# A change to a kernel

A Trainium2 kernel in Tile. Each change is traced through the code before it is run; then its result is given, and at the end why.

## The inputs

From the reference program:

~~~python
D_MODEL = 1024
BATCH = 1
SEQ = 128
DEPTH = 4
DEC_BATCH = 1
DEC_SEQ = 512
PAST_LEN = 128
GRID_W = 64
N_MIXERS = 4
N_FNET = (DEPTH + 3) // 4
N_ATTN = (DEPTH + 2) // 4
N_POOL = (DEPTH + 1) // 4
N_GMLP = DEPTH // 4
N_GROUPS = 4
GROUP_W = D_MODEL // N_GROUPS
HEAD_DIM = 128
N_Q_HEADS = D_MODEL // HEAD_DIM
N_KV_HEADS = 2
Q_PER_KV = N_Q_HEADS // N_KV_HEADS
Q_W = N_Q_HEADS * HEAD_DIM
KV_W = N_KV_HEADS * HEAD_DIM
QKV_W = Q_W + 2 * KV_W
Q_BLOCK = 128
ROPE_THETA = 10000.0
POOL_HALF = (1, 2, 4, 8)
CHUNK = 128
GMLP_W = 2 * D_MODEL
GMLP_GROUPS = 4
GMLP_GW = GMLP_W // GMLP_GROUPS
D_FF = ((8 * D_MODEL // 3 + 127) // 128) * 128
ALPHA = (2 * DEPTH) ** 0.25
BETA = (8 * DEPTH) ** -0.25
LN_EPS = 1e-6
kernel_name = "hybrid_diffusion_prefix_trunk_step"
F32 = jnp.float32
~~~

The reference program's inputs, by name, type and shape:

~~~text
x_prompt: float32 [1, 128, 1024]
x_sample: float32 [1, 512, 1024]
cache_k: float32 [1, 1, 128, 2, 128]
cache_v: float32 [1, 1, 128, 2, 128]
c: float32 [1, 1024]
c_ctx: float32 [1024]
w_mod: float32 [4, 1024, 6144]
b_mod: float32 [4, 6144]
ln_g: float32 [4, 2, 1024]
ln_b: float32 [4, 2, 1024]
ffn_w_up: float32 [4, 1024, 5632]
ffn_conv_w: float32 [4, 3, 2816]
ffn_conv_b: float32 [4, 2816]
ffn_w_down: float32 [4, 2816, 1024]
fnet_w_o: float32 [1, 1024, 1024]
attn_w_qkv: float32 [1, 1024, 1536]
attn_q_norm: float32 [1, 128]
attn_k_norm: float32 [1, 128]
attn_w_o: float32 [1, 1024, 1024]
pool_w: float32 [1, 4, 256, 256]
pool_scale: float32 [1, 1024]
gmlp_w_in: float32 [1, 1024, 4096]
gmlp_b_in: float32 [1, 4096]
gmlp_ln_g: float32 [1, 2048]
gmlp_ln_b: float32 [1, 2048]
gmlp_w_s: float32 [1, 4, 128, 128]
gmlp_b_s: float32 [1, 4, 128]
gmlp_w_o: float32 [1, 2048, 1024]
~~~

## The kernel

This version passes the check below. Parts that the changes do not touch are left out, as marked.

~~~python
import math
import types
from contextlib import ExitStack
import numpy as np
import concourse.bass as bass
import concourse.tile as tile
from concourse import mybir
F32 = mybir.dt.float32
F32R = mybir.dt.float32r
AF = mybir.ActivationFunctionType
ALU = mybir.AluOpType
AX = mybir.AxisListType
D = 1024
NK = 8
TS = 512
TP = 128
T = TS + TP
DEPTH = 4
DFF = 2816
NJ = DFF // 128
ALPHA = (2 * DEPTH) ** 0.25
EPS = 1e-6
EPS_POST = EPS / (ALPHA * ALPHA)
NQ = 8
NKV = 2
POOL_HALF = (1, 2, 4, 8)
NGRP = 4
GMW = 2 * D
HALVES = ((0, 256), (256, 640), (0, 384), (384, 640))
HW = 384
SEGS = (((0, 256, 0),), ((256, 512, 0), (512, 640, 1)), ((0, 384, 0),), ((384, 512, 0), (512, 640, 1)))
FFN_CHUNKS = ((0, 7), (7, 14), (14, 22))
SKEW = 7
HOLD = 0
KEEP = 4
PE_SUMS = False
MOD32 = (2, 0)
MODP = (1, 3)
HSKEW = 10
LAG = 2
VSKEW = 2
NORM_ACT = 0
BAND_RANGE = ((0, 136), (120, 264), (248, 392), (376, 512), (512, 640))
BAND_KIND = (0, 1, 1, 2, 3)
LNT = 7
BG = 1.0
LN_A = (1, 4, 3, 2, 1, 5, 4)
LN_B = (1, 9, 0, 0, 0, 0, 1, 9)
LN_P = (1, 1) + 20 * (2,)
V_LNG = 0
V_LNB = V_LNG + DEPTH * 2 * NK
V_BMOD = V_LNB + DEPTH * 2 * NK
V_CW = V_BMOD + DEPTH * 48
V_CB = V_CW + DEPTH * 3 * NJ
V_PS = V_CB + DEPTH * NJ
V_BU = V_PS + NK
V_QG = V_BU + 16
V_KG = V_QG + 1
V_C = V_KG + 1
V_CC = V_C + NK
V_GG = V_CC + NK
V_GB = V_GG + 16
V_N = V_GB + 16
def steps(g, n):
    for _ in range(n):
        next(g, None)
class Kern:
    def __init__(self, ctx, tc, a, upto=None, dbg=None):
        self.tc, self.nc, self.a = tc, tc.nc, a
        self.upto, self.dbg = upto, dbg
        self.n = 0
        P = lambda name, bufs, **kw: ctx.enter_context(tc.tile_pool(name=name, bufs=bufs, **kw))
        self.cp = P("cp", 1)
        self.actp = P("actp", 16)
        self.hlp = P("hlp", 6)
        self.rawp = P("rawp", 4)
        self.tmpp = P("tmpp", 5)
        self.smp = P("smp", 2)
        PS = bass.MemoryType.PSUM
        self.mmp = P("mmp", 4, space=PS)
        self.bcp = P("bcp", 3, space=PS)
        self.stp = P("stp", 1, space=PS)
    def nm(self, s):
        self.n += 1
        return f"{s}{self.n}"
    def act(self, shape=(128, 2, T), dt=F32R):
        return self.actp.tile(list(shape), dt, tag="act", name=self.nm("act"))
    def tmp(self, shape, dt=F32):
        return self.tmpp.tile(list(shape), dt, tag="tmp", name=self.nm("tmp"))
    def raw(self, shape):
        return self.rawp.tile(list(shape), F32, tag="raw", name=self.nm("raw"))
    def small(self, tag, shape, bufs=2):
        return self.smp.tile(list(shape), F32, tag=tag, name=self.nm(tag), bufs=bufs)
    def mm(self, shape=(128, 512)):
        return self.mmp.tile(list(shape), F32, tag="mm", name=self.nm("mm"))
    def bc(self, shape=(128, 512)):
        return self.bcp.tile(list(shape), F32, tag="bc", name=self.nm("bc"))
    def st(self, shape):
        return self.stp.tile(list(shape), F32, tag="st", name=self.nm("st"))
    def load(self, dst, src):
        self.nc.sync.dma_start(dst, src)
    def unit(self, src, shape, e=None):
        nc = self.nc
        r = self.raw(shape)
        self.load(r, src)
        hl = self.hlp.tile([128, 2] + list(shape[1:]), F32R, tag="hl", name=self.nm("hl"))
        nc.scalar.copy(hl[:, 0], r)
        (e or nc.vector).tensor_sub(hl[:, 1], r, hl[:, 0])
        return hl
    def split(self, dst, src):
        self.nc.scalar.copy(dst[:, 0], src)
        self.nc.vector.tensor_sub(dst[:, 1], src, dst[:, 0])
    def mm3(self, out, lhs, rhs, start, stop):
        t = self.nc.tensor
        t.matmul(out, lhs[0], rhs[0], start=start, stop=False)
        t.matmul(out, lhs[0], rhs[1], start=False, stop=False)
        t.matmul(out, lhs[1], rhs[0], start=False, stop=stop)
    def vec(self, col, n=1):
        return self.vecs[:, col:col + n]
    def consts(self):
        nc, a = self.nc, self.a
        cp = self.cp
        self.vecs = cp.tile([128, V_N], F32, name="vecs")
        self.load(self.vecs, a["vecs"])
        idt = self.raw([128, 128])
        self.load(idt, a["ident"])
        self.identr = cp.tile([128, 128], F32R, name="identr")
        nc.scalar.copy(self.identr, idt)
        self.ident = self.identr[:, :].bitcast(F32)
        self.onesD = cp.tile([128, 1], F32, name="onesD")
        nc.vector.memset(self.onesD, 1.0 / D)
        self.onesH = cp.tile([128, 1], F32, name="onesH")
        nc.vector.memset(self.onesH, 1.0 / 128)
        self.mhalf = cp.tile([128, 8], F32, name="mhalf")
        nc.vector.memset(self.mhalf, -0.5)
        self.x = cp.tile([128, NK, T], F32, name="x")
        self.cond = cp.tile([128, NK, 2], F32, name="cond")
        nc.scalar.activation(self.cond[:, :, 0], self.vec(V_C, NK), AF.Silu)
        nc.scalar.activation(self.cond[:, :, 1], self.vec(V_CC, NK), AF.Silu)
        self.condr = cp.tile([128, NK, 4], F32R, name="condr")
        nc.scalar.copy(self.condr[:, :, 0:2], self.cond)
        nc.vector.tensor_sub(self.condr[:, :, 2:4], self.cond, self.condr[:, :, 0:2])
        self.sel = cp.tile([4, 2], F32, name="sel")
        nc.vector.tensor_add(self.sel, self.ident[0:4, 0:2], self.ident[0:4, 2:4])
        self.cbc = cp.tile([128, 2, D], F32, name="cbc")
        self.aps = [cp.tile([128, T + 3], F32, name=f"ap{i}") for i in range(2)]
        self.bgq, self.bgf = [], 0.0
        self.mod = [cp.tile([128, 6, NK, 2], F32, name=f"mod{i}") for i in range(DEPTH)]
    def cond_rows(self):
        nc = self.nc
        for g in range(2):
            for i in range(2):
                ps = self.mm()
                for k in range(4):
                    nc.tensor.matmul(ps[:, 128 * k:128 * k + 128], self.cond[:, 4 * i + k, g:g + 1].to_broadcast([128, 128]),
                                     self.ident, start=True, stop=True)
                nc.scalar.copy(self.cbc[:, g, 512 * i:512 * i + 512], ps)
    def mod_post(self, L, ft, n, ps):
        nc = self.nc
        ch, kt = divmod(ft, NK)
        dst = self.mod[L][:, ch, kt:kt + n, :]
        nc.vector.tensor_tensor(out=dst, in0=ps, in1=self.vec(V_BMOD + 48 * L + ft, n).unsqueeze(2)
                                .to_broadcast([128, n, 2]), op=ALU.add)
        if ch in (1, 4):
            nc.vector.tensor_scalar(out=dst, in0=dst, scalar1=1.0, scalar2=None, op0=ALU.add)
        elif ch in (2, 5):
            nc.vector.tensor_scalar(out=dst, in0=dst, scalar1=1.0 / ALPHA, scalar2=None, op0=ALU.mult)
    def mod_mv(self, fb, pool=()):
        nc = self.nc
        ps = self.st([4, 512])
        for i in range(4):
            if fb in MOD32:
                u = self.raw_unit(self.a["wmod0"][fb, i], [128, 2, 512])
                for k in range(2):
                    nc.tensor.matmul(ps[0:2, :], self.cond[:, 2 * i + k, :], u[:, k], start=(i == 0 and k == 0),
                                     stop=(i == 3 and k == 1))
                if i < 3:
                    yield
                continue
            u = self.unit(self.a["wmod0"][fb, i], [128, 2, 512], nc.gpsimd if i in pool else None)
            for k in range(2):
                for p in range(2):
                    nc.tensor.matmul(ps, self.condr[:, 2 * i + k, :], u[:, p, k], start=(i == 0 and k == 0 and p == 0),
                                     stop=(i == 3 and k == 1 and p == 1))
            if i < 3:
                yield
        n = 2 if fb in MOD32 else 4
        sb = self.tmp([4, 512])
        nc.vector.tensor_copy(sb[0:n, :], ps[0:n, :])
        pt = self.bc([128, 4, 2])
        for i in range(4):
            nc.tensor.matmul(pt[:, i, :], sb[0:n, 128 * i:128 * i + 128], self.ident[0:2, 0:2] if n == 2 else self.sel,
                             start=True, stop=True)
        self.mod_post(0, 4 * fb, 4, pt)
        yield
    def mod_dve(self, L, f0, f1):
        nc = self.nc
        acc = self.small("macc", [128, 16, 2, 2], bufs=1)[:, 0:f1 - f0]
        for f in range(f0, f1):
            r = self.raw([128, D])
            self.load(r, self.a["wmod"][L - 1, f] if L else self.a["wmodg"][f - 40])
            for i in range(2):
                sl = slice(512 * i, 512 * i + 512)
                for g in range(2):
                    nc.vector.scalar_tensor_tensor(out=self.bc(), in0=r[:, sl], scalar=1.0, in1=self.cbc[:, g, sl],
                                                   op0=ALU.mult, op1=ALU.mult, accum_out=acc[:, f - f0, g, i:i + 1])
                yield
        nc.vector.tensor_add(acc[:, :, :, 0], acc[:, :, :, 0], acc[:, :, :, 1])
        for f in range(f0, f1, NK):
            self.mod_post(L, f, NK, acc[:, f - f0:f - f0 + NK, :, 0])
    def bg(self, n):
        self.bgf += n
        n = int(self.bgf)
        self.bgf -= n
        while n > 0 and self.bgq:
            try:
                next(self.bgq[0])
                n -= 1
            except StopIteration:
                self.bgq.pop(0)
    def bg_all(self):
        while self.bgq:
            self.bg(100)
    def m(self, L, ch, kt, g):
        return self.mod[L][:, ch, kt, g:g + 1]
    def sums_new(self, half, pe=False):
        w = HALVES[half][1] - HALVES[half][0]
        S = types.SimpleNamespace(first=None, last=None, pool=True, st=None, nt=w // 128, n=0)
        if pe:
            S.st = self.mm([128, 2, 3])
        elif w <= 256:
            t = self.tmp([128, 2, w])
            S.s = (t[:, 0], t[:, 1])
        else:
            S.s = (self.tmp([128, w]), self.tmp([128, w]))
        return S
    def sums_mm(self, S, q, x, n=None):
        for t in range(S.nt):
            self.nc.tensor.matmul(S.st[:, q, t:t + 1], x[:, 128 * t:128 * t + 128], self.onesD,
                                  start=n is None or n + q + t == 0, stop=n is None or (n, q, t) == (NK - 1, 1, S.nt - 1))
    def sums_add(self, S, z, t=None, scale=None, bias=None, pool=True):
        nc = self.nc
        src, kw = (z, {}) if t is None else (t, dict(scale=scale, bias=bias))
        n, S.n = S.n, S.n + 1
        if n == 0 and S.st is None:
            nc.scalar.activation(S.s[1], src, AF.Square, **kw)
            S.first, S.pool = z, pool
            return
        sq = self.small("lnt", [128, z.shape[1]], LNT)
        nc.scalar.activation(sq, src, AF.Square, **kw)
        if S.st is not None:
            self.sums_mm(S, 0, z, n)
            self.sums_mm(S, 1, sq, n)
            return
        nc.gpsimd.tensor_add(S.s[0], z, S.s[0] if n > 1 else S.first)
        self.sums_end(S)
        S.last = sq
    def sums_end(self, S):
        if S.last is not None:
            (self.nc.gpsimd if S.pool else self.nc.vector).tensor_add(S.s[1], S.s[1], S.last)
            S.last = None
    def ln_stats(self, S, half, eps):
        nc, v = self.nc, self.nc.vector
        a, b = HALVES[half]
        st = S.st
        if st is None:
            S.pool = False
            self.sums_end(S)
            S.st = st = self.st([128, 2, 3])
            for q in range(2):
                self.sums_mm(S, q, S.s[q])
        cv = self.small("lnv", [128, 2, 3])
        w = self.small("lnw", [128, 3])
        n = slice(0, S.nt)
        v.tensor_copy(cv[:, 0, n], st[:, 0, n])
        nc.scalar.activation(w[:, n], st[:, 0, n], AF.Square)
        v.tensor_sub(w[:, n], st[:, 1, n], w[:, n])
        v.tensor_scalar(out=w[:, n], in0=w[:, n], scalar1=0.0, scalar2=eps, op0=ALU.max, op1=ALU.add)
        nc.gpsimd.tensor_tensor(out=cv[:, 1, n], in0=w[:, n], in1=self.mhalf[:, n], op=ALU.pow)
        yield
        out = []
        for i in range(2):
            if b - a > 256:
                ps = self.bc()
            elif i == 0:
                both = self.bc()
                ps = both[:, 0:256]
            else:
                ps = both[:, 256:512]
            for t in range(S.nt):
                nc.tensor.matmul(ps[:, 128 * t:128 * t + 128], cv[:, i, t:t + 1].to_broadcast([128, 128]), self.ident,
                                 start=True, stop=True)
            out.append(ps[:, 0:b - a])
        yield out
    def ln1(self, MU, R, L, which, half, k, S=None):
        nc = self.nc
        a, b = HALVES[half]
        z = self.x[:, k, a:b]
        scale = self.vec(V_LNG + 16 * L + 8 * which + k)
        bias = self.vec(V_LNB + 16 * L + 8 * which + k)
        t = self.small("lnt", [128, b - a], LNT)
        nc.vector.tensor_sub(t, z, MU)
        nc.vector.tensor_mul(t, t, R)
        nc.scalar.activation(z, t, AF.Identity, scale=scale, bias=bias)
        if S is not None:
            self.sums_add(S, z, t, scale, bias, pool=False)
    def ln2(self, MU, R, L, ch, half, k, box):
        nc = self.nc
        a, b = HALVES[half]
        t = self.small("lnt", [128, b - a], LNT)
        nc.vector.tensor_sub(t, self.x[:, k, a:b], MU)
        nc.vector.tensor_mul(t, t, R)
        hf = box.get("hf")
        if hf is not None:
            dst = hf[k // 2][:, k % 2, a:b]
        elif half == 0:
            dst = box["h32"][:, k, :]
        else:
            dst = t
        for s0, s1, g in SEGS[half]:
            sl = slice(s0 - a, s1 - a)
            nc.scalar.activation(dst[:, sl], t[:, sl], AF.Identity, scale=self.m(L, ch + 1, k, g), bias=self.m(L, ch, k, g))
        if half == 1 and hf is None:
            h = box["h"][k]
            nc.scalar.copy(h[:, 0, a:b], t)
            (nc.gpsimd if k % 2 else nc.vector).tensor_sub(h[:, 1, a:b], t, h[:, 0, a:b])
    def late(self, box):
        a, b = HALVES[0]
        for k in range(NK):
            self.split(box["h"][k][:, :, a:b], box["h32"][:, k, :])
    def evac(self, ps, L, ch, m, half, gate=None):
        nc = self.nc
        a, _ = HALVES[half]
        for s0, s1, g in SEGS[half]:
            sc = self.m(L, ch, m, g) if gate is None else gate[:, m, g:g + 1]
            nc.vector.scalar_tensor_tensor(out=self.x[:, m, s0:s1], in0=ps[:, s0 - a:s1 - a], scalar=sc,
                                           in1=self.x[:, m, s0:s1], op0=ALU.mult, op1=ALU.add)
    def project(self, gs, units, L, ch, after, fill=None, halves=(0, 1)):
        ws = {}
        for half in halves:
            S = self.sums_new(half)
            first = half == halves[0]
            a, b = HALVES[half]
            for m in (range(NK) if first else range(NK - 1, -1, -1)):
                if first or m < NK - KEEP:
                    ws[m] = units(m)
                ps = self.mm([128, b - a])
                n = len(gs)
                for i in range(n):
                    self.mm3(ps, ws[m](i), (gs[i][:, 0, a:b], gs[i][:, 1, a:b]), i == 0, i == n - 1)
                if first and fill is not None:
                    fill()
                self.evac(ps, L, ch, m, half)
                self.sums_add(S, self.x[:, m, a:b])
                if not first:
                    i = NK - 1 - m
                    steps(ln, LN_A[i] if i < len(LN_A) else 0)
            if first:
                ln = after(half, S)
        steps(ln, 99)
        after(half, S)
    def new_h(self):
        return [self.act() for _ in range(NK)]
    def up_mm(self, hs, w, half):
        a, b = HALVES[half]
        ps = self.mm([128, b - a])
        for k in range(NK):
            self.mm3(ps, (w[:, 0, k], w[:, 1, k]), (hs[k][:, 0, a:b], hs[k][:, 1, a:b]), k == 0, k == NK - 1)
        return ps
    def up_mm32(self, h32, w):
        a, b = HALVES[0]
        ps = self.mm([128, b - a])
        for k in range(NK):
            self.nc.tensor.matmul(ps, w[:, k, :], h32[:, k, :], start=k == 0, stop=k == NK - 1)
        return ps
    def raw_unit(self, src, shape=(128, NK, 128)):
        r = self.raw(shape)
        self.load(r, src)
        return r
    def ffn_a(self, ap, ps, half):
        nc = self.nc
        if half == 0:
            nc.scalar.copy(ap[:, 1:257], ps)
        else:
            nc.scalar.copy(ap[:, 257:513], ps[:, 0:256])
            nc.scalar.copy(ap[:, 514:642], ps[:, 256:384])
    def ffn_g(self, L, j, ap, bA, bB):
        nc = self.nc
        cw = lambda i: self.vec(V_CW + (3 * L + i) * NJ + j)
        c = self.tmp([128, T])
        segs = ((slice(0, 512), 0), (slice(512, 640), 513))
        for sl, o in segs:
            n = sl.stop - sl.start
            nc.scalar.activation(c[:, sl], ap[:, o:o + n], AF.Identity, scale=cw(0), bias=self.vec(V_CB + L * NJ + j))
            for i in (1, 2):
                nc.vector.scalar_tensor_tensor(out=c[:, sl], in0=ap[:, o + i:o + i + n], scalar=cw(i), in1=c[:, sl],
                                               op0=ALU.mult, op1=ALU.add)
        nc.scalar.activation(c, c, AF.Gelu_apprx_tanh)
        g = self.tmp([128, T])
        nc.vector.tensor_mul(g[:, 0:256], c[:, 0:256], bA)
        nc.vector.tensor_mul(g[:, 256:640], c[:, 256:640], bB)
        o = self.act()
        self.split(o, g)
        return o
    def pads(self):
        for ap in self.aps:
            for c in (0, 513, 642):
                self.nc.gpsimd.memset(ap[:, c:c + 1], 0.0)
    def ffn_pre(self, L, box):
        nc, a = self.nc, self.a
        self.pads()
        box["held"], box["kept"] = [], {}
        for j in range(SKEW):
            t = self.act([128, 2, 256], F32)
            if j == SKEW - HOLD:
                self.late(box)
            for q in range(2):
                if j < SKEW - HOLD:
                    ps = self.up_mm32(box["h32"], self.raw_unit(a["wup"][L, 2 * j + q]))
                else:
                    w = box["kept"][j, q] = self.unit(a["wup"][L, 2 * j + q], [128, NK, 128])
                    ps = self.up_mm(box["h"], w, 0)
                nc.scalar.copy(t[:, q], ps)
                yield
            box["held"].append(t)
        if HOLD == 0:
            self.late(box)
    def ffn(self, L, box, side, after):
        nc, a = self.nc, self.a
        hs, held = box["h"], box["held"]
        gs = {}
        def wu(i):
            return self.unit(a["wup"][L, i], [128, NK, 128])
        def skew():
            for j in range(SKEW - 1, -1, -1):
                t = held[j]
                wa, wb = [box["kept"][j, q] if j >= SKEW - HOLD else wu(2 * j + q) for q in range(2)]
                ap = self.aps[j % 2]
                self.ffn_a(ap, t[:, 0], 0)
                self.ffn_a(ap, self.up_mm(hs, wa, 1), 1)
                self.bg(1)
                bB = self.up_mm(hs, wb, 1)
                self.bg(1)
                gs[j] = self.ffn_g(L, j, ap, t[:, 1], bB)
        def up(j):
            wa, wb = wu(2 * j), wu(2 * j + 1)
            ap = self.aps[j % 2]
            self.ffn_a(ap, self.up_mm(hs, wa, 0), 0)
            self.bg(BG)
            self.ffn_a(ap, self.up_mm(hs, wa, 1), 1)
            self.bg(BG)
            bA = self.up_mm(hs, wb, 0)
            self.bg(BG)
            bB = self.up_mm(hs, wb, 1)
            self.bg(BG)
            gs[j] = self.ffn_g(L, j, ap, bA, bB)
        def down_unit(k0, k1):
            def f(m):
                w = self.unit(a["wdn"][L, m, :, k0:k1, :], [128, k1 - k0, 128])
                return lambda i: (w[:, 0, i], w[:, 1, i])
            return f
        def down(k0, k1, last):
            us = down_unit(k0, k1)
            g = [gs[j] for j in range(k0, k1)]
            if last:
                self.project(g, us, L, 5, after, halves=(2, 3) if L in (1, 3) else (0, 1))
                return
            for m in range(NK):
                w = us(m)
                for half in range(2):
                    x0, x1 = HALVES[half]
                    ps = self.mm([128, x1 - x0])
                    for i in range(k1 - k0):
                        self.mm3(ps, w(i), (g[i][:, 0, x0:x1], g[i][:, 1, x0:x1]), i == 0, i == k1 - k0 - 1)
                    self.evac(ps, L, 5, m, half)
                    self.bg(BG)
        if L == 0:
            self.bgq.append(self.mod_dve(0, 40, 48))
        pend = None
        for ci, (k0, k1) in enumerate(FFN_CHUNKS):
            if ci == 0:
                skew()
            for j in range(max(k0, SKEW), k1):
                up(j)
                side(j)
                if pend is not None and j == k0:
                    down(*pend, False)
                    pend = None
            pend = (k0, k1)
        self.bg_all()
        down(*pend, True)
    def boundary(self, L, which, box, pre=None):
        def ln(half, S):
            st = self.ln_stats(S, half, EPS_POST)
            next(st)
            yield
            MU, R = next(st)
            yield
            if L == DEPTH - 1 and which == 1:
                a, b = HALVES[half]
                for k in range(NK):
                    self.ln1(MU, R, L, which, half, k)
                    self.load(self.a["y"][:, k, a:b], self.x[:, k, a:b])
                    yield
                return
            nL, ch = (L, 3) if which == 0 else (L + 1, 0)
            if half in (0, 2):
                if which == 1 and nL == 2:
                    box["hf"] = [self.act([128, 2, T], F32) for _ in range(NK // 2)]
                else:
                    box["h"] = self.new_h()
                    box["h32"] = self.hlp.tile([128, NK, 256], F32, tag="hl", name=self.nm("h32"))
            S = self.sums_new(half, PE_SUMS and (L, which) in ((1, 1), (2, 0)))
            for k in range(NK):
                self.ln1(MU, R, L, which, half, k, S)
                yield
            st = self.ln_stats(S, half, EPS)
            next(st)
            yield
            MU, R = next(st)
            yield
            for k in range(NK):
                self.ln2(MU, R, nL, ch, half, k, box)
                yield
        def after(half, S):
            g = ln(half, S)
            if half in (0, 2):
                return g
            for i, _ in enumerate(pre(box) if pre is not None else ()):
                sched = LN_P if half == 3 else LN_B
                steps(g, sched[i] if i < len(sched) else 0)
            steps(g, 99)
        return after
    def fnet(self, after):
        nc, a = self.nc, self.a
        def mods(*fbs):
            for fb in fbs:
                yield from self.mod_mv(fb, MODP)
        xn = [[self.act([128, 5, 256]) for _ in range(2)] for _ in range(NGRP)]
        xts = [self.act([128, D], F32) for _ in range(5)]
        m20 = mods(2, 0)
        for t in range(5):
            self.load(xts[t], a["xtok"][:, t, :])
            steps(m20, 1)
        for t in range(5):
            xt = xts[t]
            bs = self.small("bs", [128, 2, 6])
            nc.vector.bn_stats(bs[:, 0, :], xt[:, 0:512])
            nc.vector.bn_stats(bs[:, 1, :], xt[:, 512:1024])
            mv = self.small("mv", [128, 2])
            nc.vector.bn_aggr(mv, bs)
            r = self.small("r0", [128, 2])
            nc.vector.tensor_scalar(out=r[:, 0:1], in0=mv[:, 1:2], scalar1=EPS, scalar2=None, op0=ALU.add)
            nc.gpsimd.tensor_tensor(out=r[:, 1:2], in0=r[:, 0:1], in1=self.mhalf[:, 0:1], op=ALU.pow)
            nc.vector.tensor_scalar(out=xt, in0=xt, scalar1=mv[:, 0:1], scalar2=r[:, 1:2],
                                    op0=ALU.subtract, op1=ALU.mult)
            for g in range(NGRP):
                sl = slice(256 * g, 256 * g + 256)
                nc.scalar.copy(xn[g][0][:, t, :], xt[:, sl])
                (nc.gpsimd if g % 2 else nc.vector).tensor_sub(xn[g][1][:, t, :], xt[:, sl], xn[g][0][:, t, :])
        F = [self.unit(a["dft_t"][:, 2 * i:2 * i + 2, :], [128, 2, 512]) for i in range(2)]
        Fp = self.unit(a["dft_p"], [128, 128])
        o, A = [], {}
        def seq(g):
            A[g] = []
            for kt in range(2):
                k = 2 * g + kt
                sl = slice(128 * kt, 128 * kt + 128)
                ps = self.mm()
                for t in range(4):
                    self.mm3(ps, (xn[g][0][:, t, sl], xn[g][1][:, t, sl]),
                             (F[t // 2][:, 0, t % 2], F[t // 2][:, 1, t % 2]), t == 0, t == 3)
                pp = self.bc([128, 128])
                self.mm3(pp, (xn[g][0][:, 4, sl], xn[g][1][:, 4, sl]), (Fp[:, 0], Fp[:, 1]), True, True)
                at = self.tmp([128, T])
                sc = [self.m(0, 1, k, i) for i in range(2)]
                nc.scalar.activation(at[:, 0:257], ps[:, 0:257], AF.Identity, scale=sc[0])
                nc.scalar.activation(at[:, 257:322], pp[:, 0:65], AF.Identity, scale=sc[1])
                nc.scalar.activation(at[:, 322:577], ps[:, 257:512], AF.Identity, scale=sc[0])
                nc.scalar.activation(at[:, 577:640], pp[:, 65:128], AF.Identity, scale=sc[1])
                for c, gr, n in ((0, 0, TS), (257, 1, TP)):
                    nc.vector.scalar_tensor_tensor(out=at[:, c:c + 1], in0=self.m(0, 0, k, gr), scalar=math.sqrt(n),
                                                   in1=at[:, c:c + 1], op0=ALU.mult, op1=ALU.add)
                hl = self.act()
                self.split(hl, at)
                A[g].append(hl)
        def feat(g):
            Ag = A.pop(g)
            for lt in range(2):
                ls = slice(128 * lt, 128 * lt + 128)
                out = self.tmp([128, T])
                P, Q = self.mm(), self.mm()
                for kt in range(2):
                    self.mm3(P[:, 0:322], (CS[:, 0, 0, kt, ls], CS[:, 1, 0, kt, ls]),
                             (Ag[kt][:, 0, 0:322], Ag[kt][:, 1, 0:322]), kt == 0, kt == 1)
                for kt in range(2):
                    self.mm3(Q[:, 0:318], (CS[:, 0, 1, kt, ls], CS[:, 1, 1, kt, ls]),
                             (Ag[kt][:, 0, 322:640], Ag[kt][:, 1, 322:640]), kt == 0, kt == 1)
                qs = self.small("lnt", [128, 318], LNT)
                nc.scalar.copy(qs, Q[:, 0:318])
                for base, n, p0, q0 in ((0, TS, 0, 0), (512, TP, 257, 255)):
                    h = n // 2
                    p1, q = P[:, p0 + 1:p0 + h], qs[:, q0:q0 + h - 1]
                    nc.vector.tensor_copy(out[:, base:base + h + 1:h], P[:, p0:p0 + h + 1:h])
                    nc.vector.tensor_sub(out[:, base + 1:base + h], p1, q)
                    nc.vector.tensor_add(out[:, base + h + 1:base + n][:, ::-1], p1, q)
                hl = self.act()
                self.split(hl, out)
                o.append(hl)
        steps(m20, 8)
        seq(0)
        m31 = mods(3, 1)
        steps(m31, 3)
        seq(1)
        steps(m31, 5)
        CS = self.unit(a["dft_c"], [128, 2, 2, 256])
        feat(0)
        m45 = mods(4, 5)
        seq(2)
        steps(m45, 2)
        feat(1)
        steps(m45, 2)
        seq(3)
        nc.vector.tensor_copy(self.x[:, 0, 0:2], A[2][0][:, 0, 0:2].bitcast(F32))
        self.load(self.x, a["xT"])
        steps(m45, 2)
        feat(2)
        steps(m45, 2)
        feat(3)
        self.cond_rows()
        m69 = mods(8, 6, 9, 7)
        def us(m):
            w = self.unit(a["wfo"][m], [128, NK, 128])
            return lambda i: (w[:, 0, i], w[:, 1, i])
        self.project(o, us, 0, 2, after, lambda: steps(m69, 2))
    def attention_pre(self, box):
        nc, a = self.nc, self.a
        kq = [self.act([128, 2, T], F32) for _ in range((NKV + NQ) // 2)]
        msq = self.smp.tile([128, NKV + NQ, 5], F32, tag="msq", name="msq", bufs=1)
        inv = self.smp.tile([128, NKV + NQ, 5], F32, tag="rq", name="rq", bufs=1)
# ... lines 641 to 643 left out
        def flush():
            while pend:
                i, x0, x1, sq = pend.pop(0)
                n = (x1 - x0) // 128
                st = self.mm([128, 3])
                for t in range(n):
                    nc.tensor.matmul(st[:, t:t + 1], sq[:, 128 * t:128 * t + 128], self.onesH, start=True, stop=True)
                nc.vector.tensor_scalar(out=msq[:, i, x0 // 128:x1 // 128], in0=st[:, 0:n], scalar1=EPS, scalar2=None,
                                        op0=ALU.add)
        def head(i, half, ps):
            x0, x1 = HALVES[half]
            flush()
            sq = self.tmp([128, HW])[:, 0:x1 - x0]
            nc.scalar.activation(sq, ps, AF.Square)
            nc.scalar.activation(dst(i)[:, x0:x1], ps, AF.Identity, scale=self.vec(V_KG if i < NKV else V_QG))
            pend.append((i, x0, x1, sq))
        V = self.hlp.tile([128, 2, 4, 256], F32R, tag="hl", name="V")
        kp, vp = self.aps[0][:, 0:256].rearrange("p (a b) -> p a b", a=2), self.aps[0][:, 256:512]
        def vals(t, ps):
            if t < 4:
                self.split(V[:, :, t, :], ps)
            else:
                nc.scalar.copy(vp, ps)
                self.load(a["new_v"], vp)
        for i in range(HSKEW):
            head(i, 0, self.up_mm32(box["h32"], self.raw_unit(wi(i))))
            yield
        wv = [self.raw_unit(a["wv"][:, 4 * i:4 * i + 4, :], [128, 4, 256]) for i in range(2)]
        for t in range(2):
# ... lines 673 to 677 left out
            flush()
            yield
        box["heads"] = inv, msq, wi, dst, head, flush, V, kp, vp, vals
    def attention(self, box, after):
# ... lines 682 to 690 left out
        Vc = self.rawp.tile([128, 2, 256], F32R, tag="raw", name="Vc")
        self.split(Vc, cr[:, 1])
        K = []
        def rope(x):
            t = self.tmp([128, TS])
            for p in (0, 32, 64, 96):
                q = p ^ 32
                self.load(t[p:p + 32, :], x[q:q + 32, 0:TS])
            nc.vector.tensor_mul(t, t, sin)
            nc.gpsimd.tensor_mul(x[:, 0:TS], x[:, 0:TS], cos)
            nc.vector.tensor_add(x[:, 0:TS], x[:, 0:TS], t)
        def finish(i):
            nc.gpsimd.tensor_tensor(out=inv[:, i, :], in0=msq[:, i, :], in1=self.mhalf[:, 0:5], op=ALU.pow)
            x = dst(i)
            if i < NKV:
                R = [self.mm(), self.mm([128, 128])]
# ... lines 707 to 716 left out
            if i < NKV:
                hl = self.act()
                self.split(hl[:, :, 0:TS], x[:, 0:TS])
                self.split(hl[:, :, TS:T], cr[:, 0, 128 * i:128 * i + 128])
                K.append(hl)
        self.late(box)
        for i in range(NKV + NQ):
# ... lines 724 to 740 left out
        def softmax(parts, c, p):
            n = len(parts)
            mx = self.small("mx", [128, 4], 4)
            sm = self.small("sm", [128, 4], 4)
            for i, s in enumerate(parts):
                nc.vector.reduce_max(mx[:, i:i + 1], s, axis=AX.X)
# ... lines 747 to 796 left out
        def values(h, t):
            ks = slice(128 * (h // (NQ // NKV)), 128 * (h // (NQ // NKV)) + 128)
            if t == 4:
                p = pts.pop((h, 2))
                po = self.st([128, 128])
                nc.tensor.matmul(po, vp[:, ks], p[:, 128:256], start=True, stop=True)
                self.split(o[h][:, :, TS:T], po)
            elif t % 2 == 1:
                pt = pts.pop((h, t // 2))
                po = self.st([128, 256])
                for kt in range(5):
                    v = (V[:, 0, kt, ks], V[:, 1, kt, ks]) if kt < 4 else (Vc[:, 0, ks], Vc[:, 1, ks])
                    self.mm3(po, v, (pt[0][:, kt, :], pt[1][:, kt, :]), kt == 0, kt == 4)
                self.split(o[h][:, :, 256 * (t // 2):256 * (t // 2) + 256], po)
        def q_split(h):
            oh = self.act()
            self.split(oh[:, :, 0:TS], dst(NKV + h)[:, 0:TS])
            o.append(oh)
        q_split(0)
        items = [(h, t) for h in range(NQ) for t in range(5)]
# ... lines 817 to 825 left out
        def us(m):
            w = self.unit(a["wao"][m], [128, NK, 128])
            return lambda i: (w[:, 0, i], w[:, 1, i])
        self.project(o, us, 1, 2, after)
    def pool_pre(self, box):
# ... lines 831 to 833 left out
        gate = self.smp.tile([128, NK, 2], F32, tag="pgate", name="pgate", bufs=1)
# ... lines 835 to 839 left out
        for i in range(2):
            self.load(band[i], a["band"][i])
        def hw(ts):
            for i in range(2):
                for t in ts:
                    ps = self.mm()
                    for gi in range(2):
                        for kt in range(2):
                            nc.tensor.matmul(ps[:, 256 * gi:256 * gi + 256], box["hf"][2 * i + gi][:, kt, 128 * t:128 * t + 128],
                                             w[i][:, gi, kt, :], start=(gi == 0 and kt == 0), stop=(gi == 1 and kt == 1))
                    nc.scalar.copy(u[t][:, 512 * i:512 * i + 512], ps)
        def mix(half):
            x0, x1 = HALVES[half]
            S = self.sums_new(half, PE_SUMS)
            for m in range(NK):
                ps = self.mm([128, x1 - x0])
                nc.tensor.matmul(ps, zero[:, 0:128], zero[:, 0:x1 - x0], start=True, stop=False)
                for t in range(5):
                    lo, hi = BAND_RANGE[t]
# ... lines 859 to 862 left out
                    nc.tensor.matmul(ps[:, c0 - x0:c1 - x0], u[t][:, 128 * m:128 * m + 128],
                                     band[m // 4][:, (m // 2) % 2, BAND_KIND[t], c0 - off:c1 - off], start=False,
                                     stop=(t == 4 or BAND_RANGE[t + 1][0] >= x1))
                self.evac(ps, 2, 2, m, half, gate)
                self.sums_add(S, self.x[:, m, x0:x1], pool=False)
            return S
        box["pool"] = hw, mix
        hw((0, 1, 2))
        yield
        ln = self.after[2, 0](0, mix(0))
        yield
        for _ in ln:
            yield
    def pool(self, box, after):
        hw, mix = box["pool"]
        hw((3, 4))
        after(1, mix(1))
    def gmlp_pre(self, box):
# ... lines 881 to 884 left out
        def vt(f, t):
            return v0[f][:, t, :] if f < 2 else v[f // 2][:, t, 128 * (f % 2):128 * (f % 2) + 128]
        stats = self.tmp([128, 5, 9, 6])
        def v_post(fb, t, ps, bias):
            z = self.tmp([128, 512])
            nc.vector.tensor_add(z, ps, bias)
            for f, i, n in (((0, 0, 1), (1, 1, 1), (2, 2, 2)) if fb == 0 else ((4 * fb, 0, 2), (4 * fb + 2, 2, 2))):
                d = vt(f, t) if n == 1 else v[f // 2][:, t, :]
                nc.scalar.activation(d, z[:, 128 * i:128 * i + 128 * n], AF.Gelu_apprx_tanh)
                nc.vector.bn_stats(stats[:, t, (f + 2) // 2 if f > 1 else f, :], d)
        def v_bias(fb):
            bias = self.tmp([128, 512])
            self.load(bias, a["gbc"][:, fb])
            return bias
        for fb in range(VSKEW):
            ps = [self.mm(), self.mm()]
            for i in range(4):
                w = self.raw_unit(a["wgv"][fb, i], [128, 2, 512])
                for k in (2 * i, 2 * i + 1):
                    for t in range(2):
                        nc.tensor.matmul(ps[t], h32[:, k, 128 * t:128 * t + 128], w[:, k % 2], start=k == 0, stop=k == NK - 1)
                yield
            bias = v_bias(fb)
            for t in range(2):
                v_post(fb, t, ps[t], bias)
        box["v"] = vt, v, stats, v_post, v_bias
    def gmlp(self, box, after):
# ... lines 912 to 925 left out
        mv = self.smp.tile([128, 5, 2], F32, tag="vmv", name="vmv", bufs=1)
        rv = self.smp.tile([128, 5], F32, tag="vrv", name="vrv", bufs=1)
        for t in range(5):
            nc.vector.bn_aggr(mv[:, t, :], stats[:, t])
        nc.vector.tensor_scalar(out=rv, in0=mv[:, :, 1], scalar1=EPS, scalar2=None, op0=ALU.add)
        rv2 = self.smp.tile([128, 5], F32, tag="vrv2", name="vrv2", bufs=1)
        nc.gpsimd.tensor_tensor(out=rv2, in0=rv, in1=self.mhalf[:, 0:5], op=ALU.pow)
# ... lines 933 to 936 left out
        nm = self.smp.tile([128, 5], F32, tag="vnm", name="vnm", bufs=1)
# ... lines 938 to 945 left out
        def chain(k0, k1, last):
            g = gs[k0:k1]
            def us2():
                box = {}
                def us(m):
                    if k1 - k0 == 8:
                        w = self.unit(a["wgo"][m // 2, :, m % 2, k0:k1, :], [128, 8, 128])
                        return lambda i: (w[:, 0, i], w[:, 1, i])
                    if m % 2 == 0 or m // 2 not in box:
                        box[m // 2] = self.unit(a["wgo"][m // 2, :, :, k0:k1, :], [128, 2, k1 - k0, 128])
                    w = box[m // 2]
                    return lambda i: (w[:, 0, m % 2, i], w[:, 1, m % 2, i])
                return us
# ... lines 959 to 962 left out
            for m in range(NK):
                w = us(m)
                for half in range(2):
                    x0, x1 = HALVES[half]
                    ps = self.mm([128, x1 - x0])
                    for i in range(k1 - k0):
                        self.mm3(ps, w(i), (g[i][:, 0, x0:x1], g[i][:, 1, x0:x1]), i == 0, i == k1 - k0 - 1)
                    self.evac(ps, 3, 2, m, half)
        early = [self.hlp.tile([128, 2, T], F32R, tag="hl", name=self.nm("g")) for _ in range(3)]
# ... lines 972 to 974 left out
        for f in range(16):
# ... lines 976 to 985 left out
            for half in range(2):
                x0, x1 = HALVES[half]
                ps = self.up_mm(hs, wu, half)
                nc.scalar.activation(u[:, x0:x1], ps, AF.Gelu_apprx_tanh, bias=self.vec(V_BU + f))
            s1, s2 = self.mm([128, 4, 128]), self.mm([128, 1, 128])
            for t in range(5):
                dst = s1[:, t, :] if t < 4 else s2[:, 0, :]
                nc.tensor.matmul(dst, xf[:, t, :], wsT[:, gr, :], start=True, stop=True)
            c = self.small("lnt", [128, 1, 128], LNT)
            nc.vector.scalar_tensor_tensor(out=c, in0=wsum[:, gr:gr + 1, :], scalar=self.vec(V_GB + f), in1=bsb[:, gr:gr + 1, :],
                                           op0=ALU.mult, op1=ALU.add)
# ... lines 997 to 1003 left out
            self.split(hl, gf)
            gs.append(hl)
            if f + 1 in bounds:
                chain(*bounds[f + 1], f == 15)
    def dump(self):
        for k in range(NK):
            self.load(self.a["y"][:, k, :], self.x[:, k, :])
# ... lines 1011 to 1015 left out
        self.after = {k: self.boundary(*k, boxes[k], pre.get(k)) for k in boxes}
        for L in range(DEPTH):
# ... lines 1018 to 1023 left out
            def side(j, nxt=L + 1, L=L):
                if j == 7 and nxt < DEPTH:
                    self.bgq += [self.mod_dve(nxt, 16 * i, 16 * i + 16) for i in range(3)]
# ... lines 1027 to 1029 left out
def _c(a):
    return np.ascontiguousarray(a)
def _fm(a):
    a = a.reshape(a.shape[:-1] + (a.shape[-1] // 128, 128))
    return np.moveaxis(a, -1, 0)
# ... lines 1035 to 1037 left out
    def dft_seq(n):
        k = np.arange(n)
        ang = 2 * np.pi * (np.outer(k, k) % n) / n
        c, s = np.cos(ang) / np.sqrt(n), np.sin(ang) / np.sqrt(n)
        return np.concatenate([c[:, :n // 2 + 1], s[:, 1:n // 2]], 1)
# ... lines 1043 to 1085 left out
    def wtiles(w):
        kk, mm = w.shape
        return w.reshape(kk // 128, 128, mm // 128, 128).transpose(2, 1, 0, 3)
# ... lines 1089 to 1108 left out
_OUTS = {"y": (128, NK, T), "new_k": (2, 128, 128), "new_v": (128, 256)}
def kernel(**inputs):
    import concourse.bacc as _bacc
    from concourse.bass_utils import run_bass_kernel_spmd as _run
    ins = _layout({k: np.asarray(v) for k, v in inputs.items()})
    nc = _bacc.Bacc("TRN2", target_bir_lowering=False, num_devices=1)
    aps, arrays = {}, {}
    for n, v in ins.items():
        arrays[f"in_{n}"] = v
        aps[n] = nc.dram_tensor(f"in_{n}", v.shape, F32, kind="ExternalInput").ap()
    for n, s in _OUTS.items():
        aps[n] = nc.dram_tensor(f"out_{n}", s, F32, kind="ExternalOutput").ap()
# ... lines 1121 to 1128 left out
~~~

## The check

Each version is built for the chip and then run in the instruction-level simulator with its race detector on. The run must end, and the outputs must be finite and agree with the reference within bounds. A version can fail by a data race, a semaphore race, a deadlock, NaN or inf, wrong values, a read of memory that it has not written, or a refusal by the build. The simulator fills memory that was never written with NaN and refuses most reads of bytes that still belong to an earlier tile. Tile gives a tile its slot at its first write; tiles of one tag take their slots in the order in which the code first writes them, while other ready work may be reordered; a deadlock over slots is found when the kernel is built.

## Change 1, to the kernel above

~~~diff
--- before.py
+++ after.py
@@ -43,6 +43,10 @@
 BAND_RANGE = ((0, 136), (120, 264), (248, 392), (376, 512), (512, 640))
 BAND_KIND = (0, 1, 1, 2, 3)
 LNT = 7
+AHEAD = (1, 2)
+AHEAD_L = 3
+TOGETHER = False
+TOG = ((2, 0),)
 BG = 1.0
 LN_A = (1, 4, 3, 2, 1, 5, 4)
 LN_B = (1, 9, 0, 0, 0, 0, 1, 9)
@@ -259,7 +263,7 @@
         if S.last is not None:
             (self.nc.gpsimd if S.pool else self.nc.vector).tensor_add(S.s[1], S.s[1], S.last)
             S.last = None
-    def ln_stats(self, S, half, eps):
+    def ln_stats(self, S, half, eps, together):
         nc, v = self.nc, self.nc.vector
         a, b = HALVES[half]
         st = S.st
@@ -280,7 +284,7 @@
         yield
         out = []
         for i in range(2):
-            if b - a > 256:
+            if b - a > 256 or not together:
                 ps = self.bc()
             elif i == 0:
                 both = self.bc()
@@ -292,23 +296,29 @@
                                  start=True, stop=True)
             out.append(ps[:, 0:b - a])
         yield out
-    def ln1(self, MU, R, L, which, half, k, S=None):
+    def centre(self, MU, half, ahead):
+        a, b = HALVES[half]
+        ts = []
+        for k in range(NK + ahead):
+            if k < NK:
+                t = self.small("lnt", [128, b - a], LNT)
+                self.nc.vector.tensor_sub(t, self.x[:, k, a:b], MU)
+                ts.append(t)
+            if k >= ahead:
+                yield k - ahead, ts[k - ahead]
+    def ln1(self, t, R, L, which, half, k, S=None):
         nc = self.nc
         a, b = HALVES[half]
         z = self.x[:, k, a:b]
         scale = self.vec(V_LNG + 16 * L + 8 * which + k)
         bias = self.vec(V_LNB + 16 * L + 8 * which + k)
-        t = self.small("lnt", [128, b - a], LNT)
-        nc.vector.tensor_sub(t, z, MU)
         nc.vector.tensor_mul(t, t, R)
         nc.scalar.activation(z, t, AF.Identity, scale=scale, bias=bias)
         if S is not None:
             self.sums_add(S, z, t, scale, bias, pool=False)
-    def ln2(self, MU, R, L, ch, half, k, box):
+    def ln2(self, t, R, L, ch, half, k, box):
         nc = self.nc
         a, b = HALVES[half]
-        t = self.small("lnt", [128, b - a], LNT)
-        nc.vector.tensor_sub(t, self.x[:, k, a:b], MU)
         nc.vector.tensor_mul(t, t, R)
         hf = box.get("hf")
         if hf is not None:
@@ -491,15 +501,16 @@
         down(*pend, True)
     def boundary(self, L, which, box, pre=None):
         def ln(half, S):
-            st = self.ln_stats(S, half, EPS_POST)
+            together = TOGETHER or (L, which) in TOG
+            st = self.ln_stats(S, half, EPS_POST, together)
             next(st)
             yield
             MU, R = next(st)
             yield
             if L == DEPTH - 1 and which == 1:
                 a, b = HALVES[half]
-                for k in range(NK):
-                    self.ln1(MU, R, L, which, half, k)
+                for k, t in self.centre(MU, half, AHEAD_L):
+                    self.ln1(t, R, L, which, half, k)
                     self.load(self.a["y"][:, k, a:b], self.x[:, k, a:b])
                     yield
                 return
@@ -511,16 +522,16 @@
                     box["h"] = self.new_h()
                     box["h32"] = self.hlp.tile([128, NK, 256], F32, tag="hl", name=self.nm("h32"))
             S = self.sums_new(half, PE_SUMS and (L, which) in ((1, 1), (2, 0)))
-            for k in range(NK):
-                self.ln1(MU, R, L, which, half, k, S)
+            for k, t in self.centre(MU, half, AHEAD[0]):
+                self.ln1(t, R, L, which, half, k, S)
                 yield
-            st = self.ln_stats(S, half, EPS)
+            st = self.ln_stats(S, half, EPS, together)
             next(st)
             yield
             MU, R = next(st)
             yield
-            for k in range(NK):
-                self.ln2(MU, R, nL, ch, half, k, box)
+            for k, t in self.centre(MU, half, AHEAD[1]):
+                self.ln2(t, R, nL, ch, half, k, box)
                 yield
         def after(half, S):
             g = ln(half, S)
~~~

### Trace

1. The hunks in order.
 - Constants: AHEAD = (1, 2), AHEAD_L = 3, TOGETHER = False, TOG = ((2, 0),). No buffer is touched.
 - `ln_stats` takes `together`. With `b - a > 256 or not together`, a 256-wide half gets two tiles of tag "bc" (3 PSUM slots), one for MU and one for R, where it had one shared tile `both`.
 - New generator `centre` allocates the "lnt" tiles (7 slots), writes them with `tensor_sub`, and runs `ahead` tiles ahead of the consumer.
 - `ln1` and `ln2` take `t` and lose their own allocation and subtraction.
 - `boundary` computes `together` and drives all three loops through `centre`.

2. Signatures and names. `ln_stats` is called twice in `boundary`, both times with `together`. `ln1` is called twice and `ln2` once, each with `t` in the former MU place. `ln1` still uses `z`, and both functions still use R. In `ln2`, `a, b` remain for `hf[k // 2][:, k % 2, a:b]`. No other caller is printed; lines 682 to 690, 817 to 825, 959 to 962, 1011 to 1015 and others are left out, so nothing is claimed of them.

3. Does `centre` yield the right pairs? Ahead 1: trip 0 makes t0 and yields nothing. Trip 1 makes t1 and yields (0, t0). Trip 4 makes t4 and yields (3, t3). Trip 8 makes nothing and yields (7, t7). Ahead 2: trip 2 yields (0, t0) and trip 9 yields (7, t7). Ahead 3: trip 10 yields (7, t7). There are eight yields each time, so the counts that LN_A, LN_B and LN_P assume stand.

4. Does the early read of x see the right value? For ln1, t(k+1) reads `self.x[:, k + 1, a:b]` before `ln1` of k writes `x[:, k, a:b]`: another k. x[k+1] is written by its own `ln1` later, after its subtraction. For ln2, `centre` starts only after all eight `ln1` have been emitted, so x is the normalised one. The interleaved project writes the other half's columns through SEGS, (256, 640) against (0, 256) or (384, 640) against (0, 384). In the last boundary the `load` to y reads x[:, k] after `ln1` of k. The values are those of before.

5. Operands. `tensor_sub(t, x, MU)` has one SBUF and one PSUM input; `tensor_mul(t, t, R)` likewise. A VectorE instruction may take one PSUM tensor input, as the Trainium skill's PSUM page states, and that is what these have. With nt = 2, the matmuls write columns 0 to 255 of each new tile, and `ps[:, 0:b - a]` reads exactly 256. Nothing unwritten is read. Each matmul has `start=True` on its own columns and accumulates nothing, so clearing a bank's bits does no harm.

6. The "bc" slots: can four be live? Ordinary project: the first half's ln holds MU1 and R1 during the second half's matmuls, which use "mm" only. MU2 takes the third slot. R2 needs one of MU1 or R1; all their readers were emitted with ln1 of k = 7, before `next(st)`. That closes. After `steps(ln, 99)` the second half's ln starts, and its tiles follow the same way.

7. Other "bc" users inside such a window: `mod_mv` (pt), `mod_dve` (scratch output) and `pp` in fnet. In fnet, fill runs `steps(m69, 2)` eight times, 16 steps for 4 blocks of 4 yields, all in the first half, before ln is created. `mod_dve` runs through `self.bg`, and `self.bg_all()` stands before `down(*pend, True)`. None falls inside an ln in the printed lines.

8. The nested case is pool_pre, run while (1, 1) half 3 (384 to 640, width 256) is in progress. Call that ln g, now two tiles, and the (2, 0) half 0 ln P, which is in TOG and takes one.
 - i = 0: hw; g one step, statistics, no "bc".
 - i = 1: mix(0), P created; g writes A (MU) and B (R).
 - i = 2: P statistics; g ln1 0, 1.
 - i = 3: P writes C. Live: A, B, C = 3. g ln1 2, 3.
 - i = 4: P ln1 0; g 4, 5. i = 5: P 1; g 6, 7. A and B have no later reader.
 - i = 6: P 2; g second statistics, then D and E, which take the slots of A and B. Live: C, D, E = 3.
 - i = 7 to 10: P 3 to 6; g ln2 0 to 7. D and E end.
 - i = 11: P 7. i = 12, 13: P second statistics, then one tile F.
 The count never exceeds 3. Had (2, 0) not been in TOG, it would have reached 4 at i = 3; the tuple closes this. `pool` later calls `after(1, mix(1))` when P is exhausted; its width 384 takes two tiles, as any half 1 does.

9. The "lnt" slots, 7 in all. Within one ln1 step at ahead 1: t(k), t(k+1), sq(k-1) in `S.last`, and the new sq(k), 4 at the peak. Between steps t(k+1) and sq(k) stay, 2. In ln2 at ahead 2: peak 3, between steps 2. In the last boundary at ahead 3: peak 4, held 3, without sums.
 Project beside ln: its `S.last` holds 1, with ln peak 4, so 5; its own `sums_add` has 2 live with ln holding at most 3, so 5. Fine.

10. Nested again. i = 5: P at its peak has 4 with g holding t6 and sq5, 6. Then g at its peak has 4 with P holding 2, 6. i = 8: P has t4, t5, sq3, sq4, while g in ln2 holds t2, t3: 6. g's ln2 peak of 3 with P's 2 gives 5. mix(0)'s pending square is added at i = 2 in `ln_stats`, before P has any t; g then holds no "lnt" tile, as its first comes in that trip's steps. The maximum is 6 of 7.

11. Would a fixed rotation of slots matter? From i = 7: P t4 is number 0, P sq3 1, four g tiles 2 to 5, P t5 6, P sq4 7. With slot number n mod 7, sq4 would want t4's slot while reading t4. Tile's slots come from a pool of free ones rather than by number, and sq3's predecessors and g's t0, t1 are free by then, so sq4 finds one. This is the tightest place. First writes keep code order, and each tile's earlier readers depend only on instructions emitted before it, so no cycle forms.

12. Other tags: "st" (1 slot) is written and fully read before each first yield of `ln_stats`, as before. "lnv" and "lnw" see the same order. Space: no pool grows; "lnt" stays 7 times 384 fp32.

13. Ordering between engines: Tile orders accesses to each tile; the new tiles are ordinary ones, and reuse waits for the subtractions and multiplications that read them. No bank is shared by two live tiles.

14. Weighing: arithmetic is unchanged, and slot counts reach 3 of 3 for "bc" and 6 of 7 for "lnt". The riskiest access is D and E in the pool overlap, closed by `(L, which) in TOG` leaving P one tile. The forecast is a pass, with a slot deadlock as the remaining risk.

Verdict before the run: it passes the check (chance of passing: 88 in 100).

### Result

The version passed the check.

## Why change 1 passed

A near version deadlocked:

~~~text
DeadlockException: Deadlock detected!
Tile raw2509_15303 (needed by I-15304, InstDMACopy from kernel.py::105) is waiting for a slot of tag 'raw' of pool 'rawp' (bufs=4); all of that tag's slots are held by raw2351_14659, raw2352_14661, raw2482_15193, raw2487_15220.
Tile bc2397_14839 (needed by I-14840, InstMatmult from kernel.py::295) is waiting for a slot of tag 'bc' of pool 'bcp' (bufs=3); all of that tag's slots are held by bc2386_14802, bc2387_14805, bc2396_14836.
If the tiles on a line above must be live at the same time, raise bufs= for their tag or give some of them another tag.
  line 1131, in kernel: with tile.TileContext(nc) as tc, ExitStack() as ctx:
~~~

From that version to this one (the hunks that bear on the fault; 3 others are left out):

~~~diff
--- before.py
+++ after.py
@@ -44,6 +44,8 @@
 BAND_KIND = (0, 1, 1, 2, 3)
 LNT = 7
-AHEAD = 1
+AHEAD = (1, 2)
+AHEAD_L = 3
 TOGETHER = False
+TOG = ((2, 0),)
 BG = 1.0
 LN_A = (1, 4, 3, 2, 1, 5, 4)
@@ -264,5 +264,5 @@
             (self.nc.gpsimd if S.pool else self.nc.vector).tensor_add(S.s[1], S.s[1], S.last)
             S.last = None
-    def ln_stats(self, S, half, eps):
+    def ln_stats(self, S, half, eps, together):
         nc, v = self.nc, self.nc.vector
         a, b = HALVES[half]
@@ -285,5 +285,5 @@
         out = []
         for i in range(2):
-            if b - a > 256 or not TOGETHER:
+            if b - a > 256 or not together:
                 ps = self.bc()
             elif i == 0:
@@ -502,5 +502,6 @@
     def boundary(self, L, which, box, pre=None):
         def ln(half, S):
-            st = self.ln_stats(S, half, EPS_POST)
+            together = TOGETHER or (L, which) in TOG
+            st = self.ln_stats(S, half, EPS_POST, together)
             next(st)
             yield
@@ -522,13 +523,13 @@
                     box["h32"] = self.hlp.tile([128, NK, 256], F32, tag="hl", name=self.nm("h32"))
             S = self.sums_new(half, PE_SUMS and (L, which) in ((1, 1), (2, 0)))
-            for k, t in self.centre(MU, half):
+            for k, t in self.centre(MU, half, AHEAD[0]):
                 self.ln1(t, R, L, which, half, k, S)
                 yield
-            st = self.ln_stats(S, half, EPS)
+            st = self.ln_stats(S, half, EPS, together)
             next(st)
             yield
             MU, R = next(st)
             yield
-            for k, t in self.centre(MU, half):
+            for k, t in self.centre(MU, half, AHEAD[1]):
                 self.ln2(t, R, nL, ch, half, k, box)
                 yield
~~~

The tight place is the three-slot "bc" tag in the pool overlap. `pool_pre` drives the (2, 0) half-0 `ln`, called P, while `after` steps the (1, 1) half-3 `ln`, called g. Both halves are 256 wide, and by `LN_P` g writes MU and R two trips before P writes its own. `TOG = ((2, 0),)`, through `if b - a > 256 or not together:`, gives P one shared tile, so the count stops at three.

In the near version `not TOGETHER` gave P two tiles. Its message shows this: bc2386 and bc2387 fit g's MU and R, bc2396 fits P's MU, and bc2397 fits P's R, left waiting. Counting `nm` calls from bc2386 agrees: three tiles for P's statistics ("st", "lnv", "lnw"), one sum tile, four "lnt" tiles for g, then bc2396.

Likely link, not named by the message: g's last MU reader first writes the "lnt" tile t7. In code order that follows P's second square, which needs P's R. First writes of one tag keep code order, so the wait closes on itself.

Rule, from the task's statement of Tile and the message: tiles that must be live at the same time must fit `bufs`. The kernel before the change shared `both` at every 256-wide half, so g and P took one tile each.

On a chip. No chip run of this version is shown, and a pass in the simulator leaves that open.

The trace in hindsight. The forecast was right. Step 8 decided it: its count of four at i = 3 without `TOG` is the state that the near version's message reports, and its count of three with `TOG` holds on recount.

Step 10 has a false entry: "i = 5: P at its peak has 4 with g holding t6 and sq5, 6". P is then at k = 1; its k = 0 call wrote its square straight into `S.s[1]` and left `S.last` empty, so P has t1, t2 and sq1, three, and the total is 5. The maximum of 6 still holds, later in that trip and at i = 8.

The result settles the slot deadlock that step 14 left as the remaining risk. Step 2 left callers in omitted lines open.

To carry over. When a change splits one PSUM tile into two, count the tag's live tiles trip by trip wherever two generators that use it are interleaved, and find the line that keeps the count within `bufs`.
